# A change to a kernel

A Trainium2 kernel in Tile for eight cores. Each change is traced through the code before it is run; then its result is given, and at the end why.

## The inputs

From the reference program:

~~~python
D_MODEL = 1024
BATCH = 1
SEQ = 1024
DEPTH = 1
GRID_W = 64
CTX_LEN = 256
EPS = 1e-6
GLA_HEADS = 4
GLA_DK = D_MODEL // (2 * GLA_HEADS)
GLA_DV = D_MODEL // GLA_HEADS
GLA_WIDTH = GLA_HEADS * GLA_DV
GLA_RANK = 16
GLA_TAU = 16.0
GLA_CHUNK = 64
DIFF_DK = 64
DIFF_DV = 2 * DIFF_DK
DIFF_HEADS = D_MODEL // DIFF_DV
DIFF_WIDTH = DIFF_HEADS * DIFF_DV
Q_BLOCK = 128
ROPE_BASE = 10000.0
ROPE_AXIS_DIM = DIFF_DK // 2
IN_SIZES = (GLA_HEADS * GLA_DK, GLA_HEADS * GLA_DK, GLA_WIDTH, GLA_WIDTH, 2 * GLA_RANK,
            DIFF_HEADS * 2 * DIFF_DK, DIFF_HEADS * 2 * DIFF_DK, DIFF_WIDTH, DIFF_WIDTH,
            D_MODEL, D_MODEL)
IN_WIDTH = sum(IN_SIZES)
kernel_name = 'hybrid_gla_diffattn_gated_parallel_block'
_drawn_inputs = setup_float32
def setup_float32(seed: int = 0) -> dict:
    key = jax.random.key(0)
    ks = jax.random.split(key, 17)
    nrm = lambda k, shape, s: jax.random.normal(k, shape, jnp.float32) * s
    return {
        'x': nrm(ks[0], (BATCH, SEQ, D_MODEL), 1.0),
        'c': nrm(ks[1], (BATCH, D_MODEL), 1.0),
        'ctx': nrm(ks[2], (BATCH, CTX_LEN, D_MODEL), 1.0),
        'c_ctx': nrm(ks[3], (D_MODEL,), 1.0),
        'w_ada': nrm(ks[4], (DEPTH, D_MODEL, 3 * D_MODEL), D_MODEL ** -0.5),
        'b_ada': nrm(ks[5], (DEPTH, 3 * D_MODEL), 0.02),
        'w_in': nrm(ks[6], (DEPTH, D_MODEL, IN_WIDTH), D_MODEL ** -0.5),
        'gla_w_decay': nrm(ks[7], (DEPTH, 2, GLA_RANK, GLA_HEADS * GLA_DK), GLA_RANK ** -0.5),
        'gla_b_decay': nrm(ks[8], (DEPTH, 2, GLA_HEADS * GLA_DK), 0.1),
        'gla_norm': 1.0 + nrm(ks[9], (DEPTH, GLA_DV), 0.02),
        'diff_q_norm': 1.0 + nrm(ks[10], (DEPTH, DIFF_DK), 0.02),
        'diff_k_norm': 1.0 + nrm(ks[11], (DEPTH, DIFF_DK), 0.02),
        'diff_lambda': nrm(ks[12], (DEPTH, 4, DIFF_DK), 0.1),
        'diff_norm': 1.0 + nrm(ks[13], (DEPTH, DIFF_DV), 0.02),
        'w_br_gla': nrm(ks[14], (DEPTH, GLA_WIDTH, D_MODEL), GLA_WIDTH ** -0.5),
        'w_br_diff': nrm(ks[15], (DEPTH, DIFF_WIDTH, D_MODEL), DIFF_WIDTH ** -0.5),
        'w_out': nrm(ks[16], (DEPTH, D_MODEL, D_MODEL), D_MODEL ** -0.5),
    }
def setup_float32(seed=0):
    import zlib
    import numpy as np
    out = dict(_drawn_inputs(seed))
    spreads = {}
    factors = {'ctx': 2.682,
     'gla_b_decay': 4.365,
     'gla_norm': 8.0,
     'diff_q_norm': 8.0,
     'diff_k_norm': 8.0,
     'diff_lambda': 8.0,
     'diff_norm': 8.0}
    for name, (base, spread) in spreads.items():
        noise = np.random.default_rng([zlib.crc32(name.encode()), seed]).standard_normal(out[name].shape)
        drawn = base * np.exp(spread * noise) if base else spread * noise
        out[name] = __import__('jax').numpy.asarray(drawn.astype(out[name].dtype))
    for name, factor in factors.items():
        out[name] = (out[name] * factor).astype(out[name].dtype)
    return out
def setup_inputs():
    return {k: jnp.asarray(v).astype(jnp.bfloat16) for k, v in setup_float32(0).items()}
~~~

## The kernel

This version passes the check below.

~~~python
import contextlib
import math
import numpy as np
import ml_dtypes
import concourse.bass as bass
import concourse.tile as tile
from concourse import mybir
BF = mybir.dt.bfloat16
F32 = mybir.dt.float32
F32R = mybir.dt.float32r
F16 = mybir.dt.float16
AF = mybir.ActivationFunctionType
ALU = mybir.AluOpType
AX = mybir.AxisListType
ALL = ("core_a", "core_b", "hbm")
GROUPS = [list(range(8))]
EPS = 1e-6
LAM_INIT = 0.8 - 0.6 * math.exp(0.0)
def input_shard_spec():
    return {
        "w_ada": (None, None, ALL),
        "b_ada": (None, ALL),
        "gla_w_decay": (None, None, None, ("core_a", "core_b")),
        "gla_b_decay": (None, None, ("core_a", "core_b")),
        "gla_norm": (None, "hbm"),
        "ctx": (None, ALL, None),
    }
def _constants():
    p = np.arange(128)
    ident = np.eye(128, dtype=np.float32)
    d = p % 64
    inv = 10000.0 ** (-np.arange(0, 32, 2, dtype=np.float64) / 32)
    t = np.arange(1024)
    ang = np.where((d < 32)[:, None], (t // 64)[None, :], (t % 64)[None, :]) * inv[d % 16][:, None]
    cos, sin = np.cos(ang), np.sin(ang)
    rot = np.zeros((128, 128), np.float32)
    for o in range(128):
        if o % 32 < 16:
            rot[o + 16, o] = -1.0
        else:
            rot[o - 16, o] = 1.0
    blk = ((p[:, None] // 64) == (p[None, :] // 64)) / 64.0
    j = p[:, None]
    i = p[None, :]
    trif = np.concatenate([(j <= i) * 1.0 - (j <= 63), (j <= 63) * 1.0, np.ones((128, 1))], 1) / 16
    trib = np.concatenate([(j >= i) * 1.0 - (j >= 64), (j >= 64) * 1.0, np.ones((128, 1))], 1) / 16
    mf = (j <= i) * 1.0
    mb = (j >= i) * 1.0
    ones = np.ones((128, 128))
    cb = np.concatenate([ident, rot, blk, trif, trib, ones, mf, mb], 1).astype(ml_dtypes.bfloat16)
    cf = np.concatenate([cos, sin], 1).astype(np.float32)
    return cb, cf
def kernel(tc, ins, outs):
    nc = tc.nc
    out = outs[0]
    cb_np, cf_np = _constants()
    cb_d = nc.inline_tensor(cb_np, name="cb_tab")
    cf_d = nc.inline_tensor(cf_np, name="cf_tab")
    NB = cb_np.shape[1]
    pid = nc.sync.partition_id()
    w_in = ins["w_in"]
    col = lambda n: ins[n][:, :].flatten().rearrange("(p o) -> p o", o=1)
    es = contextlib.ExitStack()
    with es:
        P = es.enter_context(tc.sbuf_pool(name="persist", bufs=1))
        W2 = es.enter_context(tc.sbuf_pool(name="work2", bufs=2))
        PS = es.enter_context(tc.psum_pool(name="ps", bufs=1))
        nc.scalar.preload_act_table_set("natural_log_exp_and_others")
        def bank(dt=F32, shape=(128, 512)):
            return PS.tile(list(shape), dt, tag="mm", bufs=3, name="mm")
        SP = PS.tile([128, 2560], F32, name="SP")
        cb = P.tile([128, NB], BF, name="cb")
        cc = P.tile([16, 128], BF, name="cc")
        wada = P.tile([128, 8, 384], BF, name="wada", tag="tagD")
        bada = P.tile([128, 3], BF, name="bada")
        xown = P.tile([128, 1024], BF, name="xown", tag="xo")
        xctx = W2.tile([128, 1024], BF, name="xctx", tag="t2k", bufs=5)[0:32, :]
        nc.scalar.dma_start(out=cc[0:8, :], in_=ins["c"][:, :].flatten().rearrange("(k p) -> k p", p=128))
        nc.sync.dma_start(out=xown[:], in_=ins["x"][0, bass.ds(pid * 128, 128), :])
        nc.scalar.dma_start(out=cb[:, 0:128], in_=cb_d[:, 0:128])
        nc.sync.dma_start(out=xctx[:], in_=ins["ctx"][0, :, :])
        nc.scalar.dma_start(out=cc[8:16, :], in_=ins["c_ctx"][:].rearrange("(k p) -> k p", p=128))
        for hh in range(2):
            nc.sync.dma_start(out=wada[:, hh * 4:hh * 4 + 4, :], in_=ins["w_ada"][0, hh * 512:(hh + 1) * 512, :].rearrange("(k p) c -> p k c", p=128))
        nc.scalar.dma_start(out=bada[:], in_=ins["b_ada"][:, :].flatten().rearrange("(k p) -> p k", p=128))
        ident = cb[:, 0:128]
        blkm = cb[:, 256:384]
        trif = cb[:, 384:514]
        trib = cb[:, 514:644]
        ones = cb[:, 644:772]
        mskf = cb[:, 772:900]
        mskb = cb[:, 900:1028]
        cf = P.tile([128, 2048], F32, name="cf", tag="tagC")
        cosT, sinT = cf[:, 0:1024], cf[:, 1024:2048]
        bulk = []
        def bload(o, i):
            bulk.append(nc.sync.dma_start(out=o, in_=i))
        def wload(name, off, dyn=None, w=128):
            t = P.tile([128, 8, w], BF, name=name, tag=name)
            sl = slice(off, off + w) if dyn is None else bass.ds(dyn * 128 + off, w)
            bload(t[:], w_in[0, :, sl].rearrange("(k p) c -> p k c", p=128))
            return t
        gv_raw = P.tile([128, 4], BF, name="gv_raw")
        nc_ms = [P.tile([128, 512], F32R, name="kz"), P.tile([33, 1280], BF, name="lrT")]
        nc.vector.memset(nc_ms[0][:].bitcast(F32), 0.0)
        nc.vector.memset(nc_ms[1][32:33, :], 1.0)
        wdec = P.tile([33, 256], BF, name="wdec")
        lam_raw = P.tile([128, 256], BF, name="lam_raw")
        nc.vector.memset(wdec[:], 0.0)
        aload = lambda o, i: nc.gpsimd.dma_start(out=o, in_=i)
        sload = []
        for r in range(2):
            aload(gv_raw[r * 64:(r + 1) * 64, 0:1], col("diff_q_norm"))
            aload(gv_raw[r * 64:(r + 1) * 64, 1:2], col("diff_k_norm"))
        aload(gv_raw[:, 2:3], col("gla_norm"))
        aload(gv_raw[:, 3:4], col("diff_norm"))
        aload(lam_raw[:], ins["diff_lambda"][:, :, :].flatten().rearrange("(o c) -> o c", o=1).to_broadcast([128, 256]))
        aload(wdec[0:16, 0:128], ins["gla_w_decay"][0, 0, :, :])
        aload(wdec[16:32, 128:256], ins["gla_w_decay"][0, 1, :, :])
        aload(wdec[32:33, :], ins["gla_b_decay"][0, :, :].flatten().rearrange("(o c) -> o c", o=1))
        nc.sync.dma_start(out=cb[:, 128:NB], in_=cb_d[:, 128:NB])
        w_dq = wload("w_dq", 3104, pid)
        w_dk = wload("w_dk", 4128, pid)
        nfree = len(bulk)
        bload(cf[:], cf_d[:, :])
        w_lr = wload("w_lr", 3072, None, 32)
        wv = P.tile([128, 8, 256], BF, name="wv", tag="tagM")
        bload(wv[:, :, 128:256], w_in[0, :, bass.ds(pid * 128 + 5152, 128)].rearrange("(k p) c -> p k c", p=128))
        bload(wv[:, :, 0:128], w_in[0, :, bass.ds(pid * 128 + 1024, 128)].rearrange("(k p) c -> p k c", p=128))
        w_gk = wload("w_gk", 512, pid // 2)
        w_gq = wload("w_gq", 0, pid // 2)
        nwo = len(bulk) - 1
        w_gg = wload("w_gg", 2048, pid)
        w_dg = wload("w_dg", 6176, pid)
        w_mg = wload("w_mg", 7200, pid)
        w_md = wload("w_md", 8224, pid)
        wbg = P.tile([128, 8, 1024], BF, name="wbg", tag="wbg")
        bload(wbg[:], ins["w_br_gla"][0, :, :].rearrange("(k p) c -> p k c", p=128))
        epsc = P.tile([128, 3], F32, name="epsc")
        nc.vector.memset(epsc[:, 2:3], math.exp(-20.0))
        nc.vector.memset(epsc[:, 0:1], EPS)
        nc.vector.memset(epsc[:, 1:2], math.log(0.125))
        xs = [P.tile([128, 4, 160], F16, name=f"xs{hh}", tag=f"xs{hh}") for hh in range(2)]
        hraw = [P.tile([128, 8, 4, 160], F16, name=f"hraw{hh}", tag=f"tagA{hh}") for hh in range(2)]
        ssx = P.tile([128, 2], F32, name="ssx")
        nc.vector.memset(ssx[:], 1.0)
        sqa = W2.tile([128, 1024], BF, tag="t2k", name="sqa", bufs=5)
        sqb = W2.tile([128, 1024], BF, tag="t2k", name="sqb", bufs=5)
        nc.scalar.activation(out=sqa[:], in_=xown[:], func=AF.Square, accum_out=ssx[:, 0:1])
        nc.vector.tensor_tensor_reduce(out=sqb[0:32, :], in0=xctx[:], in1=xctx[:], scale=1.0, scalar=0.0, op0=ALU.mult, op1=ALU.add, accum_out=ssx[0:32, 1:2])
        nc.scalar.activation(out=ssx[:], in_=ssx[:], func=AF.Ln, scale=1.0 / 1024, bias=epsc[:, 0:1])
        nc.scalar.activation(out=ssx[:], in_=ssx[:], func=AF.Exp, scale=-0.5)
        dgx = P.tile([128, 128], F16, name="dgx")
        dgc = P.tile([32, 32], F16, name="dgc")
        nc.vector.tensor_scalar(out=dgx[:], in0=ident, scalar1=ssx[:, 0:1], scalar2=None, op0=ALU.mult)
        nc.vector.tensor_scalar(out=dgc[:], in0=ident[0:32, 0:32], scalar1=ssx[0:32, 1:2], scalar2=None, op0=ALU.mult)
        for hh in range(2):
            px = SP[:, hh * 1024:(hh + 1) * 1024]
            for kk in range(4):
                k = hh * 4 + kk
                o = kk * 128
                nc.tensor.matmul(px[:, o:o + 128], xown[:, k * 128:(k + 1) * 128], dgx[:], start=True, stop=True)
            for kk in range(4):
                k = hh * 4 + kk
                nc.tensor.matmul(px[:, 512 + kk * 32:512 + kk * 32 + 32], xctx[:, k * 128:(k + 1) * 128], dgc[:], start=True, stop=True)
            xcopy = nc.vector.tensor_copy(out=xs[hh][:, :, 0:128], in_=px[:, 0:512].rearrange("p (a b) -> p a b", b=128))
            nc.scalar.copy(out=xs[hh][:, :, 128:160], in_=px[:, 512:640].rearrange("p (a b) -> p a b", b=32))
        ccT_ps = bank(BF, (128, 16))
        nc.tensor.transpose(ccT_ps[:], cc[:], ident[0:16, 0:16])
        ccf = P.tile([128, 16], F32, name="ccf")
        nc.vector.tensor_copy(out=ccf[:], in_=ccT_ps[:])
        cce = P.tile([128, 16], F32, name="cce")
        nc.scalar.activation(out=cce[:], in_=ccf[:], func=AF.Exp, scale=-1.0)
        nc.vector.tensor_scalar(out=cce[:], in0=cce[:], scalar1=1.0, scalar2=None, op0=ALU.add)
        nc.vector.reciprocal(out=cce[:], in_=cce[:])
        sc = P.tile([128, 2, 8], BF, name="sc")
        nc.vector.tensor_tensor(out=sc[:].rearrange("p a b -> p (a b)"), in0=ccf[:], in1=cce[:], op=ALU.mult)
        mod_ps = bank(F32, (128, 3, 2))
        for jj in range(3):
            for k in range(8):
                nc.tensor.matmul(mod_ps[:, jj, :], wada[:, k, jj * 128:(jj + 1) * 128], sc[:, :, k], start=(k == 0), stop=(k == 7))
        badaf = P.tile([128, 3], F32, name="badaf")
        nc.vector.tensor_copy(out=badaf[:], in_=bada[:])
        mine = P.tile([128, 3, 2], F32, name="mine")
        mod = P.tile([128, 8, 6], F32, name="mod")
        for a in range(2):
            nc.vector.tensor_tensor(out=mine[:, :, a], in0=mod_ps[:, :, a], in1=badaf[:], op=ALU.add)
        with tc.collective(replica_groups=GROUPS, shared_outs=[hraw[0][:], mod[:], hraw[1][:]], sems=3) as c:
            gsem = lambda hh, rv: c.remote_dma_broadcast_einops(hraw[hh][:].rearrange("p r k c -> p r (k c)"), xs[hh][:].rearrange("p k c -> p (k c)"), remote_sem=rv, repeat="R p f -> S p R f")
            i0 = gsem(0, c.sems[0])
            gath = [c.last_trigger]
            i1 = c.remote_dma_broadcast_einops(mod[:], mine[:].rearrange("p a b -> p (a b)"), remote_sem=c.sems[1], repeat="R p f -> S p R f")
            i2 = gsem(1, c.sems[2])
            gath.append(c.last_trigger)
            c.wait_inc(c.sems[0], i0, acquire=[hraw[0][:]])
            c.wait_inc(c.sems[1], i1, acquire=[mod[:]])
            c.wait_inc(c.sems[2], i2, acquire=[hraw[1][:]])
        for b_ in bulk[nfree:]:
            tc.add_manual_dep(b_.ins, gath[-1].ins.name, mybir.DependencyInfo(mybir.DependencyClass.Sync, mybir.DependencyReason.DATA), reason="bulk after gather")
        for _ in range(13):
            wu = bank()
            nc.tensor.matmul(wu[:], ident, xown[:, 0:512], start=True, stop=True)
        modv = mod[:].rearrange("p r (j a) -> p (r j) a", a=2)
        sc1 = P.tile([128, 8, 2], F32, name="sc1")
        nc.vector.tensor_scalar(out=sc1[:], in0=modv[:, 8:16, :], scalar1=1.0, scalar2=None, op0=ALU.add)
        shf = P.tile([128, 8, 2], F32, name="shf")
        nc.vector.tensor_copy(out=shf[:], in_=modv[:, 0:8, :])
        hm = [P.tile([128, 8, 4, 128], F16, name=f"hm{hh}", tag=f"tagB{hh}") for hh in range(2)]
        hc = P.tile([128, 8, 256], F16, name="hc")
        for k in range(8):
            hr, ho = hraw[k // 4], hm[k // 4]
            kk = k % 4
            nc.vector.tensor_scalar(out=ho[:, :, kk, 0:128], in0=hr[:, :, kk, 0:128], scalar1=sc1[:, k, 0:1], scalar2=shf[:, k, 0:1], op0=ALU.mult, op1=ALU.add)
            nc.scalar.activation(out=hc[:, k, :].rearrange("p (a b) -> p a b", b=32), in_=hr[:, :, kk, 128:160], func=AF.Identity, scale=sc1[:, k, 1:2], bias=shf[:, k, 1:2])
        def hmov(k, c0, n):
            t = hm[k // 4]
            if c0 >= 1024:
                return hc[:, k, :]
            return t[:, c0 // 128:(c0 + n) // 128, k % 4, :]
        def hstat(k, i):
            t = hm[k // 4]
            if i >= 8:
                return hc[:, k, (i - 8) * 128:(i - 7) * 128]
            return t[:, i, k % 4, :]
        wo = []
        for hh in range(2):
            t = P.tile([128, 4, 1024], BF, name=f"wo{hh}", tag=f"tagA{hh}")
            wl = nc.sync.dma_start(out=t[:], in_=ins["w_out"][0, hh * 512:(hh + 1) * 512, :].rearrange("(k p) c -> p k c", p=128))
            tc.add_manual_dep(wl.ins, bulk[nwo].ins.name, mybir.DependencyInfo(mybir.DependencyClass.Sync, mybir.DependencyReason.DATA), reason="w_out last")
            wo += [t[:, kk, :] for kk in range(4)]
        gains = P.tile([128, 4], F32, name="gains")
        late = nc.vector.tensor_copy(out=gains[:], in_=gv_raw[:])
        tc.add_manual_dep(late.ins, xcopy.ins.name, mybir.DependencyInfo(mybir.DependencyClass.NoSync, mybir.DependencyReason.DATA), reason="after the gather's operands")
        nc.vector.tensor_scalar(out=gains[:, 2:3], in0=gains[:, 2:3], scalar1=0.5, scalar2=None, op0=ALU.mult)
        nc.vector.tensor_scalar(out=gains[:, 3:4], in0=gains[:, 3:4], scalar1=0.5 * (1.0 - LAM_INIT), scalar2=None, op0=ALU.mult)
        rotr = P.tile([128, 128], F32R, name="rotr")
        nc.vector.tensor_copy(out=rotr[:], in_=cb[:, 128:256])
        lprod = P.tile([128, 2, 64], F32, name="lprod")
        lv = lam_raw[:].rearrange("p (a b d) -> p a b d", a=2, b=2)
        late = nc.vector.tensor_tensor(out=lprod[:], in0=lv[:, :, 0, :], in1=lv[:, :, 1, :], op=ALU.mult)
        tc.add_manual_dep(late.ins, xcopy.ins.name, mybir.DependencyInfo(mybir.DependencyClass.NoSync, mybir.DependencyReason.DATA), reason="after the gather's operands")
        lsum = P.tile([128, 2], F32, name="lsum")
        nc.vector.tensor_reduce(out=lsum[:], in_=lprod[:], axis=AX.X, op=ALU.add)
        lexp = P.tile([128, 2], F32, name="lexp")
        nc.scalar.activation(out=lexp[:], in_=lsum[:], func=AF.Exp)
        nlam = P.tile([128, 1], F32, name="nlam")
        nc.vector.tensor_tensor(out=nlam[:], in0=lexp[:, 1:2], in1=lexp[:, 0:1], op=ALU.subtract)
        nc.vector.tensor_scalar(out=nlam[:], in0=nlam[:], scalar1=-LAM_INIT, scalar2=None, op0=ALU.add)
        def projT(o, w, c0, n):
            for k in range(8):
                nc.tensor.matmul(o, w[:, k, :], hmov(k, c0, n), start=(k == 0), stop=(k == 7))
            return o
        qT = P.tile([128, 1024], F32R, name="qT")
        kT = P.tile([128, 1280], F32R, name="kT")
        rq = P.tile([128, 8, 2], F32, name="rq")
        def rope(ps, gcol, dst, rr, c0):
            if rr is None:
                qg = ps[c0][1]
            else:
                qg = W2.tile([128, 512], F32R, tag="t2k", name="qg", bufs=5)
                nc.vector.scalar_tensor_tensor(out=qg[:], in0=ps[:, c0:c0 + 512], scalar=gains[:, gcol:gcol + 1], in1=rr[:, c0:c0 + 512], op0=ALU.mult, op1=ALU.mult)
            rp = bank()
            nc.tensor.matmul(rp[:], rotr[:], qg[:], start=True, stop=True)
            t1 = W2.tile([128, 512], F32, tag="t2k", name="qt1", bufs=5)
            nc.gpsimd.tensor_tensor(out=t1[:], in0=qg[:].bitcast(F32), in1=cosT[:, c0:c0 + 512], op=ALU.mult)
            t2 = W2.tile([128, 512], F32, tag="t2k", name="qt2", bufs=5)
            nc.vector.tensor_tensor(out=t2[:], in0=rp[:], in1=sinT[:, c0:c0 + 512], op=ALU.mult)
            nc.vector.tensor_tensor(out=dst[:, c0:c0 + 512], in0=t1[:], in1=t2[:], op=ALU.add)
        kps = SP[:, 0:1280]
        qps = {}
        rrk = P.tile([128, 1280], F32, name="rrk", tag="tagF")
        KC = ((0, 512), (512, 512), (1024, 256))
        V = P.tile([128, 10, 256], BF, name="V")
        kz, lrT = nc_ms
        la = P.tile([128, 10, 256], BF, name="la", tag="tagF")
        gbox = []
        def g_bcast():
            g_bc = P.tile([128, 1024], BF, name="g_bc", tag="tagE")
            for hh in range(2):
                gp = bank()
                for k in range(hh * 4, hh * 4 + 4):
                    gb = W2.tile([128, 128], BF, tag="gbr", name="gbr")
                    nc.vector.tensor_copy(out=gb[:], in_=modv[:, 16 + k, 0:1].to_broadcast([128, 128]))
                    nc.tensor.matmul(gp[:, (k % 4) * 128:(k % 4 + 1) * 128], gb[:], ident, start=True, stop=True)
                nc.scalar.activation(out=g_bc[:, hh * 512:(hh + 1) * 512], in_=gp[:], func=AF.Identity, scale=0.5)
            gbox.append(g_bc)
        def fold_g():
            g_bc = gbox[0]
            for k in range(8):
                nc.gpsimd.tensor_tensor(out=wo[k], in0=wo[k], in1=g_bc[:], op=ALU.mult)
        ksq = {}
        def k_sq(c0, n):
            ksq[c0] = W2.tile([128, 512], BF, tag="qsq", name="qsq", bufs=3)[:, 0:n]
            nc.scalar.activation(out=ksq[c0], in_=kps[:, c0:c0 + n], func=AF.Square)
        def k_rms(c0, n):
            ms = bank()[:, 0:n]
            nc.tensor.matmul(ms, blkm, ksq[c0], start=True, stop=True)
            nc.scalar.activation(out=rrk[:, c0:c0 + n], in_=ms, func=AF.Ln, bias=epsc[:, 0:1])
            nc.scalar.activation(out=rrk[:, c0:c0 + n], in_=rrk[:, c0:c0 + n], func=AF.Exp, scale=-0.5)
        msq_box = []
        def q_proj(c0):
            ps = projT(bank()[:], w_dq, c0, 512)
            sq = W2.tile([128, 512], BF, tag="qsq", name="qsq", bufs=3)
            nc.scalar.activation(out=sq[:], in_=ps, func=AF.Square)
            qg = W2.tile([128, 512], F32R, tag="t2k", name="qg", bufs=5)
            nc.scalar.activation(out=qg[:], in_=ps, func=AF.Identity, scale=gains[:, 0:1])
            qps[c0] = (sq, qg)
        def q_rms():
            msq = bank(F32, (128, 8, 2))
            for c0 in (0, 512):
                for s in range(4):
                    nc.tensor.matmul(msq[:, c0 // 128 + s, :], qps[c0][0][:, s * 128:(s + 1) * 128], cb[:, 256:384:64], start=True, stop=True)
            nc.scalar.activation(out=rq[:], in_=msq[:], func=AF.Ln, bias=epsc[:, 0:1])
            nc.scalar.activation(out=rq[:], in_=rq[:], func=AF.Exp, scale=-0.5, bias=epsc[:, 1:2])
        def k_ctx():
            nc.vector.scalar_tensor_tensor(out=kT[:, 1024:1280], in0=kps[:, 1024:1280], scalar=gains[:, 1:2], in1=rrk[:, 1024:1280], op0=ALU.mult, op1=ALU.mult)
            nc.vector.tensor_copy(out=kz[0:64, 0:256], in_=kT[0:64, 1024:1280].bitcast(F32))
        def kz_b():
            nc.scalar.copy(out=kz[64:128, 256:512], in_=kT[64:128, 0:256].bitcast(F32))
        def lr_proj(c0, n):
            ps = projT(bank()[0:32, 0:n], w_lr, c0, n)
            nc.vector.tensor_copy(out=lrT[0:32, c0:c0 + n], in_=ps)
        def v_proj(i2):
            ps = bank()
            for s in range(2):
                i = i2 * 2 + s
                for k in range(8):
                    nc.tensor.matmul(ps[:, s * 256:(s + 1) * 256], hstat(k, i), wv[:, k, :], start=(k == 0), stop=(k == 7))
            (nc.vector.tensor_copy if i2 % 2 else nc.scalar.copy)(out=V[:, i2 * 2:i2 * 2 + 2, :].rearrange("p a b -> p (a b)"), in_=ps[:])
        def z_la(i2):
            z = bank()
            for s in range(2):
                i = i2 * 2 + s
                nc.tensor.matmul(z[:, s * 256:(s + 1) * 256], lrT[:, i * 128:(i + 1) * 128], wdec[:], start=True, stop=True)
            e = W2.tile([128, 512], F32, tag="t2k", name="lae", bufs=5)
            nc.vector.tensor_scalar(out=e[:], in0=z[:], scalar1=-20.0, scalar2=None, op0=ALU.max)
            nc.scalar.activation(out=e[:], in_=e[:], func=AF.Exp, scale=-1.0)
            nc.scalar.activation(out=e[:], in_=e[:], func=AF.Ln, scale=math.exp(-20.0), bias=epsc[:, 2:3])
            nc.vector.scalar_tensor_tensor(out=la[:, i2 * 2:i2 * 2 + 2, :].rearrange("p a b -> p (a b)"), in0=z[:], scalar=-20.0, in1=e[:], op0=ALU.min, op1=ALU.subtract)
        Ep = [P.tile([128, 10, 130], F32, name=f"Ep{dd}", tag=f"Ep{dd}") for dd in range(2)]
        En = [P.tile([128, 10, 128], BF, name=f"En{dd}", tag=f"En{dd}") for dd in range(2)]
        def decays(dd, lo, hi):
            ps = bank()
            for i in range(lo, hi):
                o = (i - lo) * 130
                nc.tensor.matmul(ps[:, o:o + 130], la[:, i, dd * 128:(dd + 1) * 128], (trif, trib)[dd], start=True, stop=True)
            v = ps[:, 0:(hi - lo) * 130].rearrange("p (a b) -> p a b", b=130)
            nc.scalar.activation(out=Ep[dd][:, lo:hi, :], in_=v, func=AF.Exp)
            nc.scalar.activation(out=En[dd][:, lo:hi, :], in_=v[:, :, 0:128], func=AF.Exp, scale=-1.0)
        qs = [P.tile([128, 8, 128], BF, name=f"qs{dd}") for dd in range(2)]
        ks = [P.tile([128, 10, 128], BF, name=f"ks{dd}", tag=f"ks{dd}") for dd in range(2)]
        kb = [P.tile([128, 10, 128], BF, name=f"kb{dd}", tag=f"kb{dd}") for dd in range(2)]
        kst = [P.tile([128, 10, 128], BF, name=f"kst{dd}", tag=("tagF", "tagE")[dd]) for dd in range(2)]
        Z = [P.tile([128, 8, 128], BF, name=f"Z{dd}") for dd in range(2)]
        St = [P.tile([128, 128], F32, name=f"St{dd}") for dd in range(2)]
        gT = [P.tile([128, 1024], BF, name=f"gT{n}") for n in range(2)]
        m_send = P.tile([128, 8, 256], BF, name="m_send", tag="Ep0")
        m_recv = P.tile([128, 8, 256], BF, name="m_recv", tag="tagC")
        a_send = P.tile([128, 8, 256], BF, name="a_send")
        a_recv = P.tile([128, 8, 256], BF, name="a_recv", tag="tagD")
        PH = ((0, 80), (80, 128))
        b_send = [P.tile([128, 8, 80], BF, name="b_send0", tag="En0"), P.tile([128, 8, 48], BF, name="b_send1", tag="xs0")]
        b_recv = [P.tile([128, 8, 80], BF, name="b_recv0", tag="En1"), P.tile([128, 8, 48], BF, name="b_recv1", tag="xs1")]
        own = lambda t: t.rearrange("p (u s) -> p s u", s=8)
        f2 = lambda t: t.rearrange("p a b -> p (a b)")
        f3 = lambda t: t.rearrange("p (a b) -> p a b", b=128)
        def a2a_am():
            with tc.collective(replica_groups=GROUPS, shared_outs=[a_recv[:], m_recv[:]], sems=2) as c:
                ia = c.remote_dma_broadcast_einops(a_recv[:], a_send[:], remote_sem=c.sems[0], rearrange="R p S c -> S p R c")
                im = c.remote_dma_broadcast_einops(m_recv[:], m_send[:], remote_sem=c.sems[1], rearrange="R p S c -> S p R c")
                c.wait_inc(c.sems[0], ia, acquire=[a_recv[:]])
                c.wait_inc(c.sems[1], im, acquire=[m_recv[:]])
        def a2a(dst, src):
            with tc.collective(replica_groups=GROUPS, shared_outs=[dst[:]], sems=1) as c:
                (rv,) = c.sems
                inc = c.remote_dma_broadcast_einops(dst[:], src[:], remote_sem=rv, rearrange="R p S c -> S p R c")
                c.wait_inc(rv, inc, acquire=[dst[:]])
        def gla_k(ch):
            for c0, n in (ch,):
                ps = projT(bank()[:, 0:n], w_gk, c0, n)
                i0, i1 = c0 // 128, (c0 + n) // 128
                for dd in range(2):
                    nc.vector.tensor_tensor(out=f2(ks[dd][:, i0:i1, :]), in0=ps, in1=f2(En[dd][:, i0:i1, :]), op=ALU.mult)
                    bcol = 127 if dd == 0 else 0
                    for i in range(i0, i1):
                        nc.vector.tensor_scalar(out=kb[dd][:, i, :], in0=ks[dd][:, i, :], scalar1=Ep[dd][:, i, bcol:bcol + 1], scalar2=None, op0=ALU.mult)
        def gla_q(c0):
            if True:
                ps = projT(bank()[:], w_gq, c0, 512)
                i0, i1 = c0 // 128, c0 // 128 + 4
                for dd in range(2):
                    nc.vector.scalar_tensor_tensor(out=qs[dd][:, i0:i1, :], in0=f3(ps), scalar=128 ** -0.5, in1=Ep[dd][:, i0:i1, 0:128], op0=ALU.mult, op1=ALU.mult)
        def gla_kt(lo, hi, dd):
            if True:
                if True:
                    pt = bank(BF)
                    for i in range(lo, hi):
                        nc.tensor.transpose(pt[:, (i - lo) * 128:(i - lo + 1) * 128], kb[dd][:, i, :], ident)
                    nc.scalar.copy(out=f2(kst[dd][:, lo:hi, :]), in_=pt[:, 0:(hi - lo) * 128])
        orders = [[8, 9, 0, 1, 2, 3, 4, 5, 6, 7], [9, 8, 7, 6, 5, 4, 3, 2, 1, 0]]
        def gla_state(steps):
            for step in steps:
                u = bank(F32, (128, 2, 128)) if step < 9 else None
                for dd in range(2):
                    i = orders[dd][step]
                    if step >= 2:
                        nc.gpsimd.tensor_scalar(out=Z[dd][:, i, :], in0=St[dd][:], scalar1=Ep[dd][:, i, 128:129], scalar2=None, op0=ALU.mult)
                    if step == 9:
                        continue
                    nc.tensor.matmul(u[:, dd, :], kst[dd][:, i, :], V[:, i, 0:128], start=True, stop=True)
                    if step == 0:
                        nc.vector.tensor_copy(out=St[dd][:], in_=u[:, dd, :])
                    else:
                        nc.vector.scalar_tensor_tensor(out=St[dd][:], in0=St[dd][:], scalar=Ep[dd][:, i, 129:130], in1=u[:, dd, :], op0=ALU.mult, op1=ALU.add)
        last_tanh = [None]
        def gate(w, n, c0):
            if True:
                ps = projT(bank()[:], w, c0, 512)
                sg = W2.tile([128, 512], BF, tag="sg", name="sg")
                last_tanh[0] = nc.scalar.activation(out=sg[:], in_=ps, func=AF.Tanh, scale=0.5)
                nc.vector.scalar_tensor_tensor(out=gT[n][:, c0:c0 + 512], in0=sg[:], scalar=1.0, in1=ps, op0=ALU.add, op1=ALU.mult)
        def mix(w, jj, c0):
            if True:
                ps = projT(bank()[:], w, c0, 512)
                last_tanh[0] = nc.scalar.activation(out=m_send[:, :, jj * 128 + c0 // 8:jj * 128 + c0 // 8 + 64], in_=own(ps), func=AF.Tanh, scale=0.5)
        sms = {}
        def gla_scores(g, dd):
            if True:
                sp = bank()
                for c4 in range(4):
                    i = g * 4 + c4
                    nc.tensor.matmul(sp[:, c4 * 128:(c4 + 1) * 128], ks[dd][:, i, :], qs[dd][:, i, :], start=True, stop=True)
                sm = W2.tile([128, 4, 128], BF, tag=f"sm{dd}", name="sm")
                msk = (mskf if dd == 0 else mskb).rearrange("p (o b) -> p o b", o=1).to_broadcast([128, 4, 128])
                nc.vector.tensor_tensor(out=sm[:], in0=f3(sp[:]), in1=msk, op=ALU.mult)
                sms[g, dd] = sm
        def gla_out(g):
            oT = bank()
            for c4 in range(4):
                i = g * 4 + c4
                o = oT[:, c4 * 128:(c4 + 1) * 128]
                nc.tensor.matmul(o, V[:, i, 0:128], sms[g, 0][:, c4, :], start=True, stop=False)
                nc.tensor.matmul(o, V[:, i, 0:128], sms[g, 1][:, c4, :], start=False, stop=False)
                nc.tensor.matmul(o, Z[0][:, i, :], qs[0][:, i, :], start=False, stop=False)
                nc.tensor.matmul(o, Z[1][:, i, :], qs[1][:, i, :], start=False, stop=True)
            sq = W2.tile([128, 512], BF, tag="qsq", name="gsq", bufs=3)
            nc.scalar.activation(out=sq[:], in_=oT[:], func=AF.Square)
            nc.vector.scalar_tensor_tensor(out=a_send[:, :, g * 64:(g + 1) * 64], in0=own(oT[:]), scalar=gains[:, 2:3], in1=own(gT[0][:, g * 512:(g + 1) * 512]), op0=ALU.mult, op1=ALU.mult)
            ssp = bank()
            nc.tensor.matmul(ssp[:], ones, sq[:], start=True, stop=True)
            nc.scalar.copy(out=a_send[:, :, 128 + g * 64:192 + g * 64], in_=own(ssp[:]))
        osb = P.tile([128, 8, 128], BF, name="osb")
        oss = P.tile([128, 8], F32, name="oss")
        mhalf = P.tile([128, 4], F32, name="mhalf")
        nc.vector.memset(mhalf[:], -0.5)
        st = {}
        def attnS(qt):
            Es, Ds = [], []
            st[qt] = (Es, Ds)
            SS = [SP[:, 0:1280], SP[:, 1280:2560]]
            tk = slice(qt * 128, (qt + 1) * 128)
            nc.tensor.matmul(SP[:, 1024:1536], qT[:, tk], kz[:], start=True, stop=True)
            for c0 in (0, 512):
                for m in range(2):
                    pr = slice(m * 64, (m + 1) * 64)
                    kc = c0 + m * 256
                    nc.tensor.matmul(SP[:, m * 1536 + c0:m * 1536 + c0 + 512], qT[pr, tk], kT[pr, kc:kc + 512], start=True, stop=True)
            nm = []
            for m in range(2):
                nmx = W2.tile([128, 1], F32, tag="nmx", name="nmx", bufs=4)
                nc.vector.tensor_reduce(out=nmx[:], in_=SS[m], axis=AX.X, op=ALU.max, negate=True)
                nc.vector.tensor_tensor(out=nmx[:], in0=nmx[:], in1=rq[:, qt, m:m + 1], op=ALU.mult)
                nm.append(nmx)
            dns = []
            for m in range(2):
                E = W2.tile([128, 1280], BF, tag=f"E{m}", name="E", bufs=2)
                dn = W2.tile([128, 1], F32, tag=f"dn{m}", name="dn", bufs=2)
                nc.scalar.activation(out=E[:], in_=SS[m], func=AF.Exp, scale=rq[:, qt, m:m + 1], bias=nm[m][:], accum_out=dn[:])
                Es.append(E)
                dns.append(dn)
            for m in range(2):
                nc.vector.reciprocal(out=dns[m][:], in_=dns[m][:])
                D = W2.tile([128, 128], BF, tag=f"D{m}", name="D", bufs=2)
                if m == 0:
                    nc.vector.tensor_scalar(out=D[:], in0=ident, scalar1=dns[m][:], scalar2=None, op0=ALU.mult)
                else:
                    nc.vector.tensor_scalar(out=D[:], in0=ident, scalar1=dns[m][:], scalar2=nlam[:], op0=ALU.mult, op1=ALU.mult)
                Ds.append(D)
        def attnC(qt):
            Es, Ds = st[qt]
            AT = W2.tile([128, 10, 128], BF, tag="AT", name="AT", bufs=2)
            for gi, (lo, hi) in enumerate(((0, 4), (4, 8), (8, 10))):
                tp = bank()
                for kt in range(lo, hi):
                    o = tp[:, (kt - lo) * 128:(kt - lo + 1) * 128]
                    nc.tensor.matmul(o, Es[0][:, kt * 128:(kt + 1) * 128], Ds[0][:], start=True, stop=False)
                    nc.tensor.matmul(o, Es[1][:, kt * 128:(kt + 1) * 128], Ds[1][:], start=False, stop=True)
                nc.scalar.copy(out=f2(AT[:, lo:hi, :]), in_=tp[:, 0:(hi - lo) * 128])
            st[qt] = AT
        def attnV(qt):
            AT = st[qt]
            op = bank()
            for kt in range(10):
                nc.tensor.matmul(op[:, 0:128], AT[:, kt, :], V[:, kt, 128:256], start=(kt == 0), stop=(kt == 9))
            osq = W2.tile([128, 128], BF, tag="osq", name="osq", bufs=1)
            nc.scalar.activation(out=osq[:], in_=op[:, 0:128], func=AF.Square, accum_out=oss[:, qt:qt + 1])
            nc.vector.tensor_copy(out=osb[:, qt, :], in_=op[:, 0:128])
        def attn_out(lo, hi):
            n = hi - lo
            ro = W2.tile([128, 4], F32, tag="ro", name="ro")
            nc.vector.tensor_scalar(out=ro[:, 0:n], in0=oss[:, lo:hi], scalar1=1.0 / 128, scalar2=EPS, op0=ALU.mult, op1=ALU.add)
            nc.gpsimd.tensor_tensor(out=ro[:, 0:n], in0=ro[:, 0:n], in1=mhalf[:, 0:n], op=ALU.pow)
            ot = bank()
            for s in range(n):
                nc.vector.tensor_scalar(out=osb[:, lo + s, :], in0=osb[:, lo + s, :], scalar1=ro[:, s:s + 1], scalar2=None, op0=ALU.mult)
                nc.tensor.matmul(ot[:, s * 128:(s + 1) * 128], osb[:, lo + s, :], ident, start=True, stop=True)
            ph = int(lo >= 5)
            u = lo * 16 - PH[ph][0]
            nc.vector.scalar_tensor_tensor(out=b_send[ph][:, :, u:u + n * 16], in0=own(ot[:, 0:n * 128]), scalar=gains[:, 3:4], in1=own(gT[1][:, lo * 128:hi * 128]), op0=ALU.mult, op1=ALU.mult)
        xres = P.tile([128, 1024], BF, name="xres", tag="xo")
        nc.sync.dma_start(out=xres[:], in_=ins["x"][0, :, :].rearrange("(u s) f -> u s f", s=8)[:, bass.ds(pid, 1), :])
        yT = P.tile([128, 8, 128], BF, name="yT", tag="ks0")
        def p_diff(ph):
            lo, hi = PH[ph]
            n = hi - lo
            per = 4 if ph == 0 else 8
            for h in range(8 // per):
                pd = bank()
                for c in range(per):
                    ct = h * per + c
                    for k in range(8):
                        nc.tensor.matmul(pd[:, c * n:(c + 1) * n], wbd[k][:, ct * 128:(ct + 1) * 128], b_recv[ph][:, k, :], start=(k == 0), stop=(k == 7))
                sl = slice(h * per, (h + 1) * per)
                nc.vector.scalar_tensor_tensor(out=ty1[:, sl, lo:hi], in0=m_recv[:, sl, 128 + lo:128 + hi], scalar=1.0, in1=pd[:, 0:per * n].rearrange("p (a b) -> p a b", b=n), op0=ALU.add, op1=ALU.mult)
                nc.vector.tensor_tensor(out=yT[:, sl, lo:hi], in0=ty0[:, sl, lo:hi], in1=ty1[:, sl, lo:hi], op=ALU.add)
        fins = [P.tile([80, 1024], BF, name="fin0", tag="ks1"), P.tile([48, 1024], BF, name="fin1", tag="kb1")]
        def final(ph, hhs):
            lo, hi = PH[ph]
            n = hi - lo
            for hh in hhs:
                fo = bank()
                cs = slice(hh * 512, (hh + 1) * 512)
                nc.tensor.matmul(fo[0:n, :], ident[:, lo:hi], xres[:, cs], start=True, stop=False)
                for ct in range(8):
                    nc.tensor.matmul(fo[0:n, :], yT[:, ct, lo:hi], wo[ct][:, cs], start=False, stop=(ct == 7))
                (nc.vector.tensor_copy if hh else nc.scalar.copy)(out=fins[ph][:, cs], in_=fo[0:n, :])
        ov = out[0, :, :].rearrange("(p s) f -> p s f", s=8)
        def store(ph, with_b=False):
            lo, hi = PH[ph]
            n = hi - lo
            if ph == 0:
                fa = [P.tile([80, 8, 512], BF, name=f"fa{hh}", tag=f"tagB{hh}") for hh in range(2)]
            else:
                fb = P.tile([48, 8, 1024], BF, name="fb", tag="wbg")
                fa = [fb[:, :, hh * 512:(hh + 1) * 512] for hh in range(2)]
            fa = [t[:] if ph == 0 else t for t in fa]
            with tc.collective(replica_groups=GROUPS, shared_outs=fa + ([b_recv[1][:]] if with_b else []), sems=3 if with_b else 2) as c:
                if with_b:
                    ib = c.remote_dma_broadcast_einops(b_recv[1][:], b_send[1][:], remote_sem=c.sems[2], rearrange="R p S c -> S p R c")
                incs = [c.remote_dma_broadcast_einops(fa[hh], fins[ph][:, hh * 512:(hh + 1) * 512], remote_sem=c.sems[hh], repeat="R p f -> S p R f") for hh in range(2)]
                if with_b:
                    c.wait_inc(c.sems[2], ib, acquire=[b_recv[1][:]])
                for hh in range(2):
                    c.wait_inc(c.sems[hh], incs[hh], acquire=[fa[hh]])
            for hh in range(2):
                (nc.sync if hh else nc.scalar).dma_start(out=ov[lo:hi, :, hh * 512:(hh + 1) * 512], in_=fa[hh])
        ty0 = P.tile([128, 8, 128], F32, name="ty0", tag="tagM")
        ty1 = P.tile([128, 8, 128], F32, name="ty1", tag="Ep1")
        abox = []
        def a_norm():
            ssum = P.tile([128, 4, 128], F32, name="ssum", tag="kb0")
            av = a_recv[:].rearrange("p (h two) c -> p h two c", two=2)
            nc.vector.tensor_tensor(out=ssum[:], in0=av[:, :, 0, 128:256], in1=av[:, :, 1, 128:256], op=ALU.add)
            pre = nc.scalar.preload_act_table_set("natural_log_exp_and_others")
            nosync = mybir.DependencyInfo(mybir.DependencyClass.NoSync, mybir.DependencyReason.DATA)
            tc.add_manual_dep(pre.ins, last_tanh[0].ins.name, nosync, reason="table after the last tanh")
            ln = nc.scalar.activation(out=ssum[:], in_=ssum[:], func=AF.Ln, scale=1.0 / 256, bias=epsc[:, 0:1])
            tc.add_manual_dep(ln.ins, pre.ins.name, nosync, reason="one table for Ln and Exp")
            nc.scalar.activation(out=ssum[:], in_=ssum[:], func=AF.Exp, scale=-0.5)
            aT = P.tile([128, 4, 2, 128], BF, name="aT", tag="kb1")
            for hf in range(2):
                nc.vector.tensor_tensor(out=aT[:, :, hf, :], in0=av[:, :, hf, 0:128], in1=ssum[:], op=ALU.mult)
            aTv = aT[:].rearrange("p a b c -> p (a b) c")
            abox.append(aTv)
        def p_gla(hh):
            pg = bank()
            for c4 in range(4):
                ct = hh * 4 + c4
                for k in range(8):
                    nc.tensor.matmul(pg[:, c4 * 128:(c4 + 1) * 128], wbg[:, k, ct * 128:(ct + 1) * 128], abox[0][:, k, :], start=(k == 0), stop=(k == 7))
            sl = slice(hh * 4, hh * 4 + 4)
            nc.vector.scalar_tensor_tensor(out=ty0[:, sl, :], in0=m_recv[:, sl, 0:128], scalar=1.0, in1=f3(pg[:]), op0=ALU.add, op1=ALU.mult)
        wbd = []
        def load_wbd():
            for k, tag in enumerate(("w_dk", "w_dq", "w_gk", "w_gq", "w_gg", "w_dg", "w_mg", "w_md")):
                t = P.tile([128, 1024], BF, name=f"wbd{k}", tag=tag)
                nc.sync.dma_start(out=t[:], in_=ins["w_br_diff"][0, k * 128:(k + 1) * 128, :])
                wbd.append(t)
        L = lambda f, *a: (lambda: f(*a))
        fill = [
            (0.4, L(decays, 0, 8, 10)), (0.4, L(decays, 1, 8, 10)),
            (1.1, L(gla_k, (1024, 256))), (0.5, L(decays, 0, 0, 3)), (0.5, L(decays, 1, 0, 3)), (0.5, L(decays, 0, 3, 6)), (0.5, L(decays, 1, 3, 6)), (2.2, L(gla_k, (0, 512))),
            (0.4, L(decays, 0, 6, 8)), (0.4, L(decays, 1, 6, 8)), (0.3, L(gla_kt, 8, 10, 0)), (0.3, L(gla_kt, 8, 10, 1)), (2.2, L(gla_k, (512, 512))),
            (0.2, L(gla_state, range(0, 1))), (0.5, L(gla_kt, 0, 4, 0)), (0.5, L(gla_kt, 0, 4, 1)), (0.5, L(gla_kt, 4, 8, 0)), (0.5, L(gla_kt, 4, 8, 1)),
            (0.2, L(gla_state, range(1, 2))), (2.2, L(gla_q, 0)), (0.4, L(gla_state, range(2, 4))), (2.2, L(gla_q, 512)), (0.4, L(gla_state, range(4, 6))),
            (0.6, L(gla_scores, 0, 0)), (0.6, L(gla_scores, 0, 1)), (2.2, L(gate, w_gg, 0, 0)), (0.4, L(gla_state, range(6, 8))),
            (0.6, L(gla_scores, 1, 0)), (0.6, L(gla_scores, 1, 1)), (2.2, L(gate, w_gg, 0, 512)), (0.4, L(gla_state, range(8, 10))),
            (2.2, L(mix, w_mg, 0, 0)), (1.8, L(gla_out, 0)), (2.2, L(mix, w_mg, 0, 512)), (1.8, L(gla_out, 1)), (0.0, L(a2a, a_recv, a_send)),
            (2.2, L(mix, w_md, 1, 0)), (2.2, L(mix, w_md, 1, 512)), (0.0, L(a2a, m_recv, m_send)),
            (2.2, L(gate, w_dg, 1, 0)), (2.2, L(gate, w_dg, 1, 512)), (0.0, load_wbd), (0.0, a_norm), (0.5, L(attn_out, 0, 3)),
        ]
        total = sum(c for c, _ in fill)
        done = [0.0]
        def filler(upto):
            while fill and done[0] < upto * total:
                c, f = fill.pop(0)
                done[0] += c
                f()
        k_proj = lambda ch: projT(kps[:, ch[0]:ch[0] + ch[1]], w_dk, *ch)
        q_proj(0)
        q_proj(512)
        k_proj(KC[0])
        rope(qps, 0, qT, None, 0)
        k_proj(KC[1])
        rope(qps, 0, qT, None, 512)
        k_proj(KC[2])
        q_rms()
        k_sq(*KC[0])
        k_sq(*KC[1])
        lr_proj(1024, 256)
        k_rms(*KC[0])
        k_rms(*KC[1])
        k_sq(*KC[2])
        lr_proj(0, 512)
        rope(kps, 1, kT, rrk, 0)
        k_rms(*KC[2])
        g_bcast()
        v_proj(4)
        rope(kps, 1, kT, rrk, 512)
        kz_b()
        k_ctx()
        z_la(4)
        lr_proj(512, 512)
        fold_g()
        v_proj(0)
        attnS(0)
        z_la(0)
        v_proj(1)
        z_la(1)
        v_proj(2)
        z_la(2)
        v_proj(3)
        z_la(3)
        for qt in range(8):
            if qt < 7:
                attnS(qt + 1)
            attnC(qt)
            if qt == 7:
                final(0, (0,))
            attnV(qt)
            filler((qt + 1) / 5.5)
            if qt == 5:
                attn_out(3, 5)
                a2a(b_recv[0], b_send[0])
                p_gla(0)
                p_gla(1)
            if qt == 6:
                p_diff(0)
        attn_out(5, 8)
        final(0, (1,))
        store(0, True)
        p_diff(1)
        final(1, (0, 1))
        store(1)
~~~

## The check

Each version is built for the chip and then run in the instruction-level simulator with its race detector on. The run must end, and the outputs must be finite and agree with the reference within bounds. A version can fail by a data race, a semaphore race, a deadlock, NaN or inf, wrong values, a read of memory that it has not written, or a refusal by the build. The simulator fills memory that was never written with NaN and refuses most reads of bytes that still belong to an earlier tile. Tile gives a tile its slot at its first write; tiles of one tag take their slots in the order in which the code first writes them, while other ready work may be reordered; a deadlock over slots is found when the kernel is built.

## Change 1, to the kernel above

~~~diff
--- before.py
+++ after.py
@@ -298,8 +298,11 @@
             nc.scalar.activation(out=rrk[:, c0:c0 + n], in_=ms, func=AF.Ln, bias=epsc[:, 0:1])
             nc.scalar.activation(out=rrk[:, c0:c0 + n], in_=rrk[:, c0:c0 + n], func=AF.Exp, scale=-0.5)
         msq_box = []
-        def q_proj(c0):
-            ps = projT(bank()[:], w_dq, c0, 512)
+        def kq_group(items, ks_):
+            for o, w, c0, n in items:
+                for k in ks_:
+                    nc.tensor.matmul(o, w[:, k, :], hmov(k, c0, n), start=(k == 0), stop=(k == 7))
+        def q_post(c0, ps):
             sq = W2.tile([128, 512], BF, tag="qsq", name="qsq", bufs=3)
             nc.scalar.activation(out=sq[:], in_=ps, func=AF.Square)
             qg = W2.tile([128, 512], F32R, tag="t2k", name="qg", bufs=5)
@@ -320,6 +323,13 @@
         def lr_proj(c0, n):
             ps = projT(bank()[0:32, 0:n], w_lr, c0, n)
             nc.vector.tensor_copy(out=lrT[0:32, c0:c0 + n], in_=ps)
+        def lr_proj_x():
+            ps = bank()
+            for k in range(8):
+                for g in range(4):
+                    nc.tensor.matmul(ps[g * 32:(g + 1) * 32, 0:256], w_lr[:, k, :], hmov(k, g * 256, 256), start=(k == 0), stop=(k == 7))
+            for g in range(4):
+                (nc.scalar.copy if g % 2 else nc.vector.tensor_copy)(out=lrT[0:32, g * 256:(g + 1) * 256], in_=ps[g * 32:(g + 1) * 32, 0:256])
         def v_proj(i2):
             ps = bank()
             for s in range(2):
@@ -509,7 +519,11 @@
             n = hi - lo
             ro = W2.tile([128, 4], F32, tag="ro", name="ro")
             nc.vector.tensor_scalar(out=ro[:, 0:n], in0=oss[:, lo:hi], scalar1=1.0 / 128, scalar2=EPS, op0=ALU.mult, op1=ALU.add)
-            nc.gpsimd.tensor_tensor(out=ro[:, 0:n], in0=ro[:, 0:n], in1=mhalf[:, 0:n], op=ALU.pow)
+            if hi == 8:
+                nc.scalar.activation(out=ro[:, 0:n], in_=ro[:, 0:n], func=AF.Ln)
+                nc.scalar.activation(out=ro[:, 0:n], in_=ro[:, 0:n], func=AF.Exp, scale=-0.5)
+            else:
+                nc.gpsimd.tensor_tensor(out=ro[:, 0:n], in0=ro[:, 0:n], in1=mhalf[:, 0:n], op=ALU.pow)
             ot = bank()
             for s in range(n):
                 nc.vector.tensor_scalar(out=osb[:, lo + s, :], in0=osb[:, lo + s, :], scalar1=ro[:, s:s + 1], scalar2=None, op0=ALU.mult)
@@ -517,13 +531,11 @@
             ph = int(lo >= 5)
             u = lo * 16 - PH[ph][0]
             nc.vector.scalar_tensor_tensor(out=b_send[ph][:, :, u:u + n * 16], in0=own(ot[:, 0:n * 128]), scalar=gains[:, 3:4], in1=own(gT[1][:, lo * 128:hi * 128]), op0=ALU.mult, op1=ALU.mult)
-        xres = P.tile([128, 1024], BF, name="xres", tag="xo")
-        nc.sync.dma_start(out=xres[:], in_=ins["x"][0, :, :].rearrange("(u s) f -> u s f", s=8)[:, bass.ds(pid, 1), :])
         yT = P.tile([128, 8, 128], BF, name="yT", tag="ks0")
         def p_diff(ph):
             lo, hi = PH[ph]
             n = hi - lo
-            per = 4 if ph == 0 else 8
+            per = 4
             for h in range(8 // per):
                 pd = bank()
                 for c in range(per):
@@ -533,17 +545,24 @@
                 sl = slice(h * per, (h + 1) * per)
                 nc.vector.scalar_tensor_tensor(out=ty1[:, sl, lo:hi], in0=m_recv[:, sl, 128 + lo:128 + hi], scalar=1.0, in1=pd[:, 0:per * n].rearrange("p (a b) -> p a b", b=n), op0=ALU.add, op1=ALU.mult)
                 nc.vector.tensor_tensor(out=yT[:, sl, lo:hi], in0=ty0[:, sl, lo:hi], in1=ty1[:, sl, lo:hi], op=ALU.add)
-        fins = [P.tile([80, 1024], BF, name="fin0", tag="ks1"), P.tile([48, 1024], BF, name="fin1", tag="kb1")]
-        def final(ph, hhs):
-            lo, hi = PH[ph]
-            n = hi - lo
-            for hh in hhs:
-                fo = bank()
-                cs = slice(hh * 512, (hh + 1) * 512)
-                nc.tensor.matmul(fo[0:n, :], ident[:, lo:hi], xres[:, cs], start=True, stop=False)
-                for ct in range(8):
-                    nc.tensor.matmul(fo[0:n, :], yT[:, ct, lo:hi], wo[ct][:, cs], start=False, stop=(ct == 7))
-                (nc.vector.tensor_copy if hh else nc.scalar.copy)(out=fins[ph][:, cs], in_=fo[0:n, :])
+        fins = [P.tile([80, 1024], BF, name="fin0", tag="ks1"), P.tile([128, 512], BF, name="fin1", tag="kb1")]
+        xown_v = ins["x"][0, :, :].rearrange("(u s) f -> u s f", s=8)
+        def load_res():
+            nc.sync.dma_start(out=fins[0][:], in_=xown_v[0:80, bass.ds(pid, 1), :])
+            for hh in range(2):
+                nc.sync.dma_start(out=fins[1][hh * 64:(hh + 1) * 64, :], in_=xown_v[64:128, bass.ds(pid, 1), hh * 512:(hh + 1) * 512])
+        def final0(hh):
+            fo = bank()
+            cs = slice(hh * 512, (hh + 1) * 512)
+            for ct in range(8):
+                nc.tensor.matmul(fo[0:80, :], yT[:, ct, 0:80], wo[ct][:, cs], start=(ct == 0), stop=(ct == 7))
+            nc.vector.tensor_tensor(out=fins[0][:, cs], in0=fo[0:80, :], in1=fins[0][:, cs], op=ALU.add)
+        def final1():
+            fo = bank()
+            for ct in range(8):
+                for hh in range(2):
+                    nc.tensor.matmul(fo[hh * 64:(hh + 1) * 64, :], yT[:, ct, 64:128], wo[ct][:, hh * 512:(hh + 1) * 512], start=(ct == 0), stop=(ct == 7))
+            nc.vector.tensor_tensor(out=fins[1][:], in0=fo[:], in1=fins[1][:], op=ALU.add)
         ov = out[0, :, :].rearrange("(p s) f -> p s f", s=8)
         def store(ph, with_b=False):
             lo, hi = PH[ph]
@@ -557,7 +576,7 @@
             with tc.collective(replica_groups=GROUPS, shared_outs=fa + ([b_recv[1][:]] if with_b else []), sems=3 if with_b else 2) as c:
                 if with_b:
                     ib = c.remote_dma_broadcast_einops(b_recv[1][:], b_send[1][:], remote_sem=c.sems[2], rearrange="R p S c -> S p R c")
-                incs = [c.remote_dma_broadcast_einops(fa[hh], fins[ph][:, hh * 512:(hh + 1) * 512], remote_sem=c.sems[hh], repeat="R p f -> S p R f") for hh in range(2)]
+                incs = [c.remote_dma_broadcast_einops(fa[hh], (fins[0][:, hh * 512:(hh + 1) * 512] if ph == 0 else fins[1][hh * 64 + 16:hh * 64 + 64, :]), remote_sem=c.sems[hh], repeat="R p f -> S p R f") for hh in range(2)]
                 if with_b:
                     c.wait_inc(c.sems[2], ib, acquire=[b_recv[1][:]])
                 for hh in range(2):
@@ -607,7 +626,7 @@
             (0.6, L(gla_scores, 1, 0)), (0.6, L(gla_scores, 1, 1)), (2.2, L(gate, w_gg, 0, 512)), (0.4, L(gla_state, range(8, 10))),
             (2.2, L(mix, w_mg, 0, 0)), (1.8, L(gla_out, 0)), (2.2, L(mix, w_mg, 0, 512)), (1.8, L(gla_out, 1)), (0.0, L(a2a, a_recv, a_send)),
             (2.2, L(mix, w_md, 1, 0)), (2.2, L(mix, w_md, 1, 512)), (0.0, L(a2a, m_recv, m_send)),
-            (2.2, L(gate, w_dg, 1, 0)), (2.2, L(gate, w_dg, 1, 512)), (0.0, load_wbd), (0.0, a_norm), (0.5, L(attn_out, 0, 3)),
+            (2.2, L(gate, w_dg, 1, 0)), (2.2, L(gate, w_dg, 1, 512)), (0.0, load_wbd), (0.0, load_res), (0.0, a_norm), (0.5, L(attn_out, 0, 3)),
         ]
         total = sum(c for c, _ in fill)
         done = [0.0]
@@ -616,14 +635,19 @@
                 c, f = fill.pop(0)
                 done[0] += c
                 f()
-        k_proj = lambda ch: projT(kps[:, ch[0]:ch[0] + ch[1]], w_dk, *ch)
-        q_proj(0)
-        q_proj(512)
-        k_proj(KC[0])
+        qb = [bank(), bank()]
+        items = [(qb[0][:], w_dq, 0, 512), (qb[1][:], w_dq, 512, 512)] + [(kps[:, c0:c0 + n], w_dk, c0, n) for c0, n in KC]
+        lo4, hi4 = range(0, 4), range(4, 8)
+        kq_group(items, lo4)
+        kq_group(items[0:1], hi4)
+        q_post(0, qb[0][:])
+        kq_group(items[1:2], hi4)
+        q_post(512, qb[1][:])
+        kq_group(items[2:3], hi4)
         rope(qps, 0, qT, None, 0)
-        k_proj(KC[1])
+        kq_group(items[3:4], hi4)
         rope(qps, 0, qT, None, 512)
-        k_proj(KC[2])
+        kq_group(items[4:5], hi4)
         q_rms()
         k_sq(*KC[0])
         k_sq(*KC[1])
@@ -631,7 +655,7 @@
         k_rms(*KC[0])
         k_rms(*KC[1])
         k_sq(*KC[2])
-        lr_proj(0, 512)
+        lr_proj_x()
         rope(kps, 1, kT, rrk, 0)
         k_rms(*KC[2])
         g_bcast()
@@ -640,7 +664,6 @@
         kz_b()
         k_ctx()
         z_la(4)
-        lr_proj(512, 512)
         fold_g()
         v_proj(0)
         attnS(0)
@@ -656,7 +679,7 @@
                 attnS(qt + 1)
             attnC(qt)
             if qt == 7:
-                final(0, (0,))
+                final0(0)
             attnV(qt)
             filler((qt + 1) / 5.5)
             if qt == 5:
@@ -667,8 +690,8 @@
             if qt == 6:
                 p_diff(0)
         attn_out(5, 8)
-        final(0, (1,))
+        final0(1)
         store(0, True)
         p_diff(1)
-        final(1, (0, 1))
+        final1()
         store(1)
~~~

### Trace

1. The hunks in order.
 - `kq_group`/`q_post` replace `q_proj`: PSUM tag `mm`, `SP` columns 0:1280, `w_dq`, `w_dk`.
 - `lr_proj_x`: one `mm` bank, four 32-partition strips, copied to `lrT[0:32, 0:1024]`.
 - `attn_out`: for `hi == 8`, Ln and Exp on ScalarE replace the gpsimd `pow` on `ro`.
 - `xres` and its load (tag `xo`) are removed.
 - `p_diff`: `per = 4` in both phases.
 - `fins[1]` becomes [128, 512] in tag `kb1`; `fins[0]` stays in `ks1`. `load_res`, `final0` and `final1` are new.
 - `store`: the source for phase 1 is `fins[1][hh*64+16:hh*64+64, :]`.
 - Fill list: `load_res` goes between `load_wbd` and `a_norm`.
 - Main sequence: the projections are split in k halves, `lr_proj(0, 512)` and `lr_proj(512, 512)` go, and the `final` calls are replaced.

2. Split projections. The question is whether five open accumulation groups can clear one another. The items write `qb[0]`, `qb[1]`, `kps` 0:512, 512:1024 and 1024:1280. `SP` is 2560 fp32, five banks, so the three k parts sit in banks 0, 1 and 2; `qb` holds two `mm` banks. Each bank has one group. First trip: item 0, k = 0, `start=True`; k = 3 ends the low half; k = 4 to 7 come later without start, and k = 7 has `stop`. The Trainium skill's PSUM page limits a `first_mm` clear to the bank it writes, so no group loses bits.

3. Slots of `mm` in that stretch: 3 banks, two held by `qb`. The next `bank()` is `rp` in `rope(qps, 0, qT, None, 0)`, which takes the third, after `q_post` has read both `qb` tiles. `q_post` needs only hi4 of its own item, so `qb` releases without waiting for `rp`. For `c0 = 1024`, `hmov` gives `hc[:, k, :]`, 256 wide, equal to the output width. No cycle here.

4. `lr_proj_x`. Four groups are open in one bank: g = 0 writes partitions 0:32, g = 3 writes 96:128, each 256 columns. `w_lr[:, k, :]` has 32 columns, so each output covers exactly one quadrant, and a start in one clears only that quadrant. The column tile starts 0, 32, 64 and 96 are the permitted ones. `hmov(k, 768, 256)` is `t[:, 6:8, k % 4, :]`, 256 elements. The copies read 32 partitions each into `lrT[0:32]`, columns 0:256, then 256:512, then 512:768, and finally 768:1024; ScalarE and VectorE may both read PSUM. All 1024 columns are written before `z_la(0)` reads columns 0:256. The ones row 32 is untouched.

5. `attn_out(5, 8)`. `ro[:, 0:3]` is oss/128 + EPS, positive; Ln then Exp with scale -0.5 yields the power -0.5. `oss` is written by `attnV` through qt 7 before this. The value agrees with the old `pow`.

6. `p_diff(1)`: n = 48, `per = 4`, so 192 columns in each of two banks, sl 0:4 and 4:8. The output slices of `ty1` and `yT` are the same set as before. Closed.

7. `final0` and `final1` values. `final0` covers u 0:80 and adds the residual loaded in place. `final1` takes u 64:128; hh = 0 goes to partitions 0:64 and hh = 1 to 64:128, on separate quadrants, so the interleaved starts do not clear each other. `store` sends rows 16:64 and 80:128, which are u 80:128 (48 rows), matching `fa` of 48 partitions. The residual rows loaded are `xown_v[64:128]`, aligned with the same u. VectorE takes one PSUM and one SBUF input, both at partition 0. Values would be right.

8. Tag `kb1`. Three tiles share it with `bufs=1`: `kb[1]` from `gla_k`, `aT` from `a_norm`, and `fin1`. In the old text `fin1` was first written by `final(1, ...)`, after `aT` had been read by `p_gla`. The question is who writes it first now. `load_res` contains `nc.sync.dma_start(out=fins[1][hh * 64:(hh + 1) * 64, :], ...)`, and the fill list reads `(0.0, load_wbd), (0.0, load_res), (0.0, a_norm)`. `filler` pops from the front, so `load_res` is traced before `a_norm`, whose first write of `aT` is `nc.vector.tensor_tensor(out=aT[:, :, hf, :], ...)`.

9. First writes in tag `kb1` therefore run `kb[1]`, `fin1`, `aT`. `kb[1]` is last read by the `gla_kt` transposes, earlier in the fill list, so `fin1` gets the slot. `aT` then needs the slot back, which requires that every accessor of `fin1` has finished. Those accessors are the two loads, the add in `final1`, and the two remote sends in `store(1)`.

10. Does the last access of `fin1` need `aT`? `final1` multiplies `yT[:, ct, 64:128]`. `yT` is written in `p_diff` as `ty0 + ty1`. `ty0` is written in `p_gla` with `in1=f3(pg[:])`, and `pg` comes from matmuls on `abox[0][:, k, :]`, which is `aT`. So `aT` waits for the release of `fin1`; the release waits for `final1` and `store(1)`; these wait for `yT`, `ty0`, `pg` and `aT`. The cycle is closed with one slot and no other buffer.

11. Could something break it? The `tile()` call order does not matter, since the slot is taken at the first write, and same-tag first writes keep the code order, so `aT` cannot move ahead. `bufs=1` comes from pool `P`, and neither tile passes its own count. The costs in `fill` cannot reorder the two entries.

12. Tag `ks1` as a comparison: `ks[1]` is last read by `gla_scores(1, 1)`, before `load_res`, and `fin0` is the last tile of the tag, so it stays free of such a loop. Tag `xo` now holds only `xown`. Size of `fin1`: 1024 bytes per partition, under the 2560 bytes of `kb[1]`, so no growth.

13. Weighing. Steps 2 to 7 leave arithmetic, banks and shapes intact. Steps 8 to 11 give a circular wait on the single slot of `kb1`, certain on every schedule and met while slots are assigned, before any simulated instruction. The expected outcome is a deadlock found when the kernel is built.

Verdict before the run: it deadlocks (chance of passing: 3 in 100).

### Result

The version deadlocked.

~~~text
concourse.bass_interp.DeadlockException: Deadlock detected!
Tile aT_1505 (needed by I-1506, InstTensorTensor from kernel.py::601) is waiting for a slot of tag 'kb1' of pool 'persist' (bufs=1); all of that tag's slots are held by fin1_361.
If the tiles on a line above must be live at the same time, raise bufs= for their tag or give some of them another tag.
Core 0, ins I-1533, InstMatmult from kernel.py::609 deadlocked waiting for instruction I-1506, InstTensorTensor from kernel.py::601 to complete in instruction I-1533
Core 0, ins I-1534, InstMatmult from kernel.py::609 deadlocked waiting for instruction I-1507, InstTensorTensor from kernel.py::601 to complete in instruction I-1534
Core 0, ins I-1534, InstMatmult from kernel.py::609 deadlocked waiting for instruction I-1533, InstMatmult from kernel.py::609 to start in instruction I-1534
Core 0, ins I-1535, InstMatmult from kernel.py::609 deadlocked waiting for instruction I-1534, InstMatmult from kernel.py::609 to start in instruction I-1535
Core 0, ins I-1538, InstMatmult from kernel.py::609 deadlocked waiting for instruction I
~~~

## Trying a fix

Steps 8 to 10 found this: `aT_1505` waits for the `kb1` slot held by `fin1_361`, because `load_res` precedes `a_norm`. A repair must let both tiles live together. Tag `xo`, free since `xres` went, supplies a slot without growing memory and keeps the early residual load.

~~~diff
--- before.py
+++ after.py
@@ -546,5 +546,5 @@
                 nc.vector.scalar_tensor_tensor(out=ty1[:, sl, lo:hi], in0=m_recv[:, sl, 128 + lo:128 + hi], scalar=1.0, in1=pd[:, 0:per * n].rearrange("p (a b) -> p a b", b=n), op0=ALU.add, op1=ALU.mult)
                 nc.vector.tensor_tensor(out=yT[:, sl, lo:hi], in0=ty0[:, sl, lo:hi], in1=ty1[:, sl, lo:hi], op=ALU.add)
-        fins = [P.tile([80, 1024], BF, name="fin0", tag="ks1"), P.tile([128, 512], BF, name="fin1", tag="kb1")]
+        fins = [P.tile([80, 1024], BF, name="fin0", tag="ks1"), P.tile([128, 512], BF, name="fin1", tag="xo")]
         xown_v = ins["x"][0, :, :].rearrange("(u s) f -> u s f", s=8)
         def load_res():
~~~

`xown` is last read by the 13 warm-up matmuls, long before `load_res`, so `fin1` takes `xo` without waiting on anything of its own chain, and `aT` follows `kb[1]` directly. `fin1` needs 1024 bytes per partition in a 2048-byte slot. The remaining risk is a fault the deadlock hid: interleaved groups on separate quadrants, or remote sends starting at partitions 16 and 80. Passing is the likelier outcome. Chance of passing: 86 in 100.

The patched version passed the check.

The run confirms that `fin1` in `xo` removes the circular wait and that the rest of the change passes with it; the patched version was not run on a chip. The patch cures the fault and gives up no part of the change. "A repair must let both tiles live together" is too strong: loading `fins[1]` after `p_gla(1)` would also break the cycle, at the cost of the early load.

## Why change 1 failed

The deciding rule comes from the check's text: a tile gets its slot at its first write, and tiles of one tag are first written in code order. In the original kernel `fin1` shared `kb1` too, but its first write was in `final(1, (0, 1))`, after both `p_gla` calls, so `aT` could be released before `fin1` needed the slot.

On a chip. The build stops while the instructions are being ordered, so no program exists and nothing reaches a chip.

The trace in hindsight. Steps 8 to 10 decided it, and they hold.

Recounted: `SP` is five banks, `p_diff(1)` uses 4 × 48 = 192 columns in each of two banks, the sent rows 16:64 and 80:128 are u 80:128, and `kb[1]` takes 2560 bytes per partition against 1024 for `fin1`.

The patched version keeps the split projections, `lr_proj_x`, the Ln and Exp in `attn_out`, and `final0` and `final1`, so its pass agrees with steps 2 to 7 as far as that run goes; none of these hunks was tested alone. The trace named no second fault, and the run showed none.

To carry over. When a change moves the first write of a tile that shares its tag, redo the order of first writes in that tag against its number of slots. Then check whether any access of a tile that holds a slot depends on a later tile that waits for that slot.
